# A change to a kernel

A Trainium2 kernel in raw Bass. Each change is traced through the code before it is run; then its result is given, and at the end why.

## The inputs

From the reference program:

~~~python
D_MODEL = 1024
BATCH = 1
SEQ = 2048
DEPTH = 1
CTX_LEN = 256
GRID_W = 64
CONV_WIDTH = 512
HGRN_WIDTH = 512
MIX_WIDTH = CONV_WIDTH + HGRN_WIDTH
HGRN_HEAD_DIM = 128
HGRN_HEADS = HGRN_WIDTH // HGRN_HEAD_DIM
CONV_K = 31
CONV_PAD = (CONV_K - 1) // 2
CHUNK = 64
N_EXPERTS = 16
EXPERT_FF = D_MODEL
CAPACITY_FACTOR = 2
N_MOD = 6
EPS = 1e-6
OFF_CONV_A = 0
OFF_CONV_B = OFF_CONV_A + CONV_WIDTH
OFF_Q = OFF_CONV_B + CONV_WIDTH
OFF_I = OFF_Q + HGRN_WIDTH
OFF_FF = OFF_I + HGRN_WIDTH
OFF_FB = OFF_FF + HGRN_WIDTH
OFF_G = OFF_FB + HGRN_WIDTH
IN_COLS = OFF_G + HGRN_WIDTH
kernel_name = 'hymba_conformer_hgrn2_ecmoe_dit'
_drawn_inputs = setup_inputs
def setup_inputs(seed: int = 0) -> dict:
    key = jax.random.key(seed)
    ks = jax.random.split(key, 21)
    f32 = jnp.float32
    def nrm(k, shape, scale):
        return jax.random.normal(k, shape, f32) * scale
    return {
        'x': nrm(ks[0], (BATCH, SEQ, D_MODEL), 1.0),
        'c': nrm(ks[1], (BATCH, D_MODEL), 1.0),
        'ctx': nrm(ks[2], (BATCH, CTX_LEN, D_MODEL), 1.0),
        'c_ctx': nrm(ks[3], (D_MODEL,), 1.0),
        'ada_w': nrm(ks[4], (DEPTH, D_MODEL, N_MOD * D_MODEL), D_MODEL ** -0.5),
        'ada_b': nrm(ks[5], (DEPTH, N_MOD * D_MODEL), 0.02),
        'norm1_g': 1.0 + nrm(ks[6], (DEPTH, D_MODEL), 0.02),
        'w_in': nrm(ks[7], (DEPTH, D_MODEL, IN_COLS), D_MODEL ** -0.5),
        'conv_taps': nrm(ks[8], (DEPTH, CONV_K, CONV_WIDTH), CONV_K ** -0.5),
        'conv_bias': nrm(ks[9], (DEPTH, CONV_WIDTH), 0.02),
        'conv_ln_g': 1.0 + nrm(ks[10], (DEPTH, CONV_WIDTH), 0.02),
        'conv_ln_b': nrm(ks[11], (DEPTH, CONV_WIDTH), 0.02),
        'hgrn_lb_logits': nrm(ks[12], (DEPTH + 1, 2, HGRN_WIDTH), 0.5),
        'hgrn_norm_g': 1.0 + nrm(ks[13], (DEPTH, HGRN_WIDTH), 0.02),
        'w_out': nrm(ks[14], (DEPTH, MIX_WIDTH, D_MODEL), MIX_WIDTH ** -0.5),
        'norm2_g': 1.0 + nrm(ks[15], (DEPTH, D_MODEL), 0.02),
        'router_w': nrm(ks[16], (DEPTH, D_MODEL, N_EXPERTS), D_MODEL ** -0.5),
        'w_gate': nrm(ks[17], (DEPTH, N_EXPERTS, D_MODEL, EXPERT_FF), D_MODEL ** -0.5),
        'w_up': nrm(ks[18], (DEPTH, N_EXPERTS, D_MODEL, EXPERT_FF), D_MODEL ** -0.5),
        'w_down': nrm(ks[19], (DEPTH, N_EXPERTS, EXPERT_FF, D_MODEL), EXPERT_FF ** -0.5),
        'final_g': 1.0 + nrm(ks[20], (D_MODEL,), 0.02),
    }
def setup_inputs(seed=0):
    import zlib
    import numpy as np
    out = dict(_drawn_inputs(seed))
    spreads = {}
    factors = {'ctx': 6.908,
     'c_ctx': 5.569,
     'norm1_g': 2.703,
     'conv_bias': 16.882,
     'conv_ln_g': 34.736,
     'conv_ln_b': 38.463,
     'hgrn_norm_g': 13.742,
     'final_g': 8.747,
     'norm2_g': 8.0}
    for name, (base, spread) in spreads.items():
        noise = np.random.default_rng([zlib.crc32(name.encode()), seed]).standard_normal(out[name].shape)
        drawn = base * np.exp(spread * noise) if base else spread * noise
        out[name] = __import__('jax').numpy.asarray(drawn.astype(out[name].dtype))
    for name, factor in factors.items():
        out[name] = (out[name] * factor).astype(out[name].dtype)
    return out
~~~

## The kernel

This version passes the check below. Parts that the changes do not touch are left out, as marked.

~~~python
from contextlib import ExitStack
import concourse.bass as bass
from concourse import mybir
F32 = mybir.dt.float32
BF16 = mybir.dt.bfloat16
I32 = mybir.dt.int32
U32 = mybir.dt.uint32
ACT = mybir.ActivationFunctionType
ALU = mybir.AluOpType
AX = mybir.AxisListType
P = 128
D = 1024
# ... lines 13 to 565 left out
def heads_stage(nc, K, I, scr):
# ... lines 567 to 605 left out
    with nc.cleanup_on_exit(), ExitStack() as ctx:
# ... lines 607 to 677 left out
        def there(i, prev, cur, nxt):
            return prev if i < 0 else cur if i < NU else nxt
        def due(h, i, after, prev, cur):
            if cur and 0 <= i - after < NSEG:
                return [(h, i - after)]
            if prev and 0 <= i + NU - after < NSEG:
                return [(h - 1, i + NU - after)]
            return []
        with nc.Block() as block:
            @block.sync
            def _(sp):
# ... lines 689 to 722 left out
                def one(h, prev, cur, nxt):
                    if nxt:
                        load_w(h + 1)
                    if prev:
# ... lines 727 to 736 left out
            def _(pool):
# ... lines 738 to 792 left out
                def one(h, prev, cur, nxt):
                    for i in steps(cur):
                        if there(i + 1, prev, cur, nxt):
                            decay_k(h, i + 1)
                        for r, j in due(h, i, 10, prev, cur):
                            normed(r, j)
                        if there(i + 2, prev, cur, nxt):
                            keep(h, i + 2)
                        for r, j in due(h, i, 12, prev, cur):
                            low(r, j)
                heads(pool, one)
            @block.scalar
            def _(act):
                wait(act, lb_ok, 1)
                nc.scalar.activation(lbd[:], lbd[:], ACT.Tanh, scale=0.5).then_inc(lb_ok, 1)
                def split(h, d):
                    wait(act, w_in[d], h * 16 + 16)
                    wait(act, pj_ps, U(h, d - 1))
                    nc.scalar.activation(whi[:, d], wst[:, d], ACT.Copy).then_inc(w_hi, 1)
                def gate(h, i):
                    h, i = at(h, i)
                    p, n = i % 2, size(i)
                    wait(act, pj_ps, U(h, i) + 1)
                    wait(act, kk_ok, U(h, i - 1))
                    wait(act, lf_ok, U(h, i - 1))
                    nc.scalar.activation(G[:, p, 0:n], pj[:, 0:n], ACT.Tanh, scale=0.5).then_inc(th_ok, 1)
                def logs(h, i):
                    h, i = at(h, i)
                    p, n = i % 2, size(i)
                    wait(act, f_ok, U(h, i) + 1)
                    wait(act, at_ps, X(h, i - 1))
                    wait(act, qi_ok, X(h, i - 1))
                    nc.scalar.activation(E[:, p, 0:n], G[:, p, 0:n], ACT.Ln).then_inc(lf_ok, 1)
                def exps(h, i):
                    h, i = at(h, i)
                    p, n, nt = i % 2, size(i), tiles(i)
                    real = UNITS[i][1] >= 0
                    wait(act, d_ok, U(h, i) + 1)
                    if real:
                        nc.scalar.activation(E[:, p, 0:n], B[:, p, 0:n], ACT.Exp).then_inc(ee_ok, 1)
                        wait(act, ee_ok, X(h, i) + 1)
                    nc.scalar.activation(B[:, p, 0:n], B[:, p, 0:n], ACT.Exp, scale=-1.0).then_inc(eb_ok, 1)
                    wait(act, s_ok, U(h, i) + 1)
                    wait(act, kd_ok, U(h, i - 1))
                    wait(act, kx_ok, X(h, i - 1) * 3)
                    wait(act, qi_ok, X(h, i - 1))
                    wait(act, ch_ok, C(h, i - 1))
                    w = SMW if real else 9
                    nc.scalar.activation(se[:, p, 0:nt, 0:w], sm[:, p, 0:nt, 0:w], ACT.Exp).then_inc(es_ok, 1)
                def turn(h, i):
                    h, i = at(h, i)
                    p, n = i % 2, size(i)
                    wait(act, kt_ps, U(h, i) + 1)
                    wait(act, u_ps, U(h, i - 1))
                    nc.scalar.activation(KT[:, p, 0:n], pk[:, 0:n], ACT.Copy).then_inc(kt_ok, 1)
                def squares(r, j):
                    wait(act, o_ok, r * NX + AFTER - 1 + j)
                    if j >= 2:
                        wait(act, ms_ps, r * NSEG + j - 1)
                    nc.scalar.activation(sqb[:, j % 2], of[:, j], ACT.Square).then_inc(osq_ok, 1)
                def mean_log(r, j):
                    wait(act, ms_ps, r * NSEG + j + 1)
                    if j >= 2:
                        wait(act, y_ok, r * NSEG + j - 1)
                    nc.scalar.activation(rsb[:, j % 2], pm[:], ACT.Ln, bias=K["eps"][:, 0:1]).then_inc(ln_ok, 1)
                def inverse_root(r, j):
                    wait(act, ln_ok, r * NSEG + j + 1)
                    nc.scalar.activation(rsb[:, j % 2], rsb[:, j % 2], ACT.Exp, scale=-0.5).then_inc(rs_ok, 1)
                def half_tanh(r, j):
                    wait(act, g_in, r * 16 + 16)
                    if j >= 2:
                        wait(act, hm_ok, r * NSEG + j - 1)
                    nc.scalar.activation(tg[:, j % 2], gT[:, seg(j)], ACT.Tanh, scale=0.5).then_inc(tg_ok, 1)
                def cast(r, j):
                    wait(act, hm_ok, r * NSEG + j + 1)
                    wait(act, m_out[j % 2], r * 64 + 32 * (j // 2) + 16)
                    nc.scalar.activation(mh[:, j % 2], of[:, j], ACT.Copy).then_inc(hmh_ok, 1)
                split(0, 0)
                split(0, 1)
                gate(0, 0)
                logs(0, 0)
                gate(0, 1)
# ... lines 875 to 903 stand in the diff
                wait(dve, hpar_in, 48)
                wait(dve, m_out[0], 16)
                wait(dve, m_out[1], 16)
                nc.vector.tensor_tensor(lbd[:], lbr[:, 0], lbr[:, 1], ALU.subtract).then_inc(lb_ok, 1)
                wait(dve, lb_ok, 2)
                nc.vector.tensor_scalar(gh[:], lbd[:], -0.25, 0.25, ALU.mult, ALU.add).then_inc(lb_ok, 1)
                nc.vector.tensor_scalar(gb[:], lbd[:], 0.25, 0.75, ALU.mult, ALU.add).then_inc(lb_ok, 1)
                nc.vector.tensor_scalar(ng[:], ng[:], 0.5, None, ALU.mult).then_inc(lb_ok, 1)
                wait(dve, lb_ok, 5)
                wait(dve, msk_ok, 5)
                def split(h, d):
                    wait(dve, w_hi, h * 2 + d + 1)
                    nc.vector.tensor_tensor(wlo[:, d], wst[:, d], whi[:, d], ALU.subtract).then_inc(w_lo, 1)
                def constants(h, d):
                    nc.vector.tensor_copy(lh[:, d, 0:1], gh[:, d, bass.ds(h, 1)]).then_inc(hd_ok, 1)
                    nc.vector.tensor_copy(lh[:, d, 1:2], gb[:, d, bass.ds(h, 1)]).then_inc(hd_ok, 1)
                def forget(h, i):
                    h, i = at(h, i)
                    p, n, d = i % 2, size(i), UNITS[i][0]
                    wait(dve, th_ok, U(h, i) + 1)
                    if i < 2:
                        wait(dve, hd_ok, h * 4 + 2 * i + 2)
                    nc.vector.tensor_scalar(G[:, p, 0:n], G[:, p, 0:n], lh[:, d, 0:1], lh[:, d, 1:2], ALU.mult,
                                            ALU.add).then_inc(f_ok, 1)
                def sums(h, i):
                    h, i = at(h, i)
                    p, n, nt, d = i % 2, size(i), tiles(i), UNITS[i][0]
                    mid, end = (CH // 2 - 1, P - 1) if d == 0 else (CH // 2, 0)
                    wait(dve, lf_ok, U(h, i) + 1)
                    wait(dve, kh_ok, U(h, i - 1))
                    way = slice(0, n) if d == 0 else slice(n - 1, None, -1)
                    nc.vector.tensor_tensor_scan(B[:, p, way], segm[:, 0:n], E[:, p, way], 0.0, ALU.mult, ALU.add)\
                        .then_inc(b_ok, 1)
                    b4 = B[:, p, 0:n].rearrange("p (t b j) -> p t b j", b=BLK, j=CH)
                    b3 = B[:, p, 0:n].rearrange("p (t j) -> p t j", j=P)
                    s3 = sm[:, p, 0:nt]
                    wait(dve, b_ok, 3 * U(h, i) + 1)
                    wait(dve, es_ok, U(h, i - 1))
                    nc.vector.tensor_copy(s3[:, :, 0:4], b4[:, :, :, mid]).then_inc(b_ok, 1)
                    nc.vector.tensor_copy(s3[:, :, 8:9], b3[:, :, end:end + 1]).then_inc(b_ok, 1)
                    wait(dve, b_ok, 3 * U(h, i) + 3)
                    nc.vector.tensor_tensor(b4, b4, s3[:, :, 0:4].unsqueeze(3).broadcast_to([P, nt, BLK, CH]),
                                            ALU.subtract).then_inc(d_ok, 1)
                    ins = nc.vector.tensor_tensor(s3[:, :, 4:8], s3[:, :, 8:9].broadcast_to([P, nt, BLK]), s3[:, :, 0:4],
                                                  ALU.subtract)
                    if UNITS[i][1] >= 0:
                        for to, j0, count, c in cross(d):
                            ins = nc.vector.tensor_tensor(s3[:, :, c:c + count],
                                                          s3[:, :, to:to + 1].broadcast_to([P, nt, count]),
                                                          s3[:, :, j0:j0 + count], ALU.subtract)
                    ins.then_inc(s_ok, 1)
                def decay_q(h, i):
                    h, i = at(h, i)
                    s = UNITS[i][1]
                    if s < 0:
                        return
                    wait(dve, ee_ok, X(h, i) + 1)
                    wait(dve, q_in[s], h * 16 + 16)
                    nc.vector.tensor_tensor(E[:, i % 2], qT[:, s * SEG:(s + 1) * SEG], E[:, i % 2], ALU.mult)\
                        .then_inc(qh_ok, 1)
                def decay_q_start(h, i):
                    h, i = at(h, i)
                    p = i % 2
                    if UNITS[i][1] < 0:
                        return
                    wait(dve, qh_ok, X(h, i) + 1)
                    wait(dve, es_ok, U(h, i) + 1)
                    wait(dve, o_ps, X(h, i - 1))
                    b4 = lambda t: t[:, p].rearrange("p (t b j) -> p t b j", b=BLK, j=CH)
                    nc.vector.tensor_tensor(b4(QI), b4(E), se[:, p, :, 0:4].unsqueeze(3).broadcast_to([P, ST, BLK, CH]),
                                            ALU.mult).then_inc(qi_ok, 1)
                def mask(h, i):
                    h, i = at(h, i)
                    if UNITS[i][1] < 0:
                        return
                    if isinstance(h, int) and h == 0 and i == 2:
                        wait(dve, zero_ok, 3)
                    wait(dve, at_ps, X(h, i) + 1)
                    wait(dve, o_ps, X(h, i - 1))
                    nc.vector.memset(flag[:], 0.0)
                    nc.vector.copy_predicated(AT[:, i % 2], msk[:, UNITS[i][0]].bitcast(U32), pat[:]).then_inc(at_ok, 1)
                def chain(h, i):
                    p, d = i % 2, UNITS[i][0]
                    done = C(h, i) + 1
                    wait(dve, o_ps, X(h, i - 1))
                    wait(dve, ch_ok, C(h, i))
                    if UNITS[i][1] < 0:
                        nc.vector.memset(S[:, d, 0, :], 0.0).then_inc(ch_ok, 1)
                    else:
                        nc.vector.tensor_copy(S[:, d, 0, :], S[:, d, tiles(i - 2), :]).then_inc(ch_ok, 1)
                    wait(dve, u_ps, U(h, i) + 1)
                    wait(dve, es_ok, U(h, i) + 1)
                    for n, t in enumerate(order(i)):
                        wait(dve, ch_ok, done + n)
                        nc.vector.scalar_tensor_tensor(S[:, d, n + 1, :], S[:, d, n, :], se[:, p, t, 8:9],
                                                       pu[p][:, t * P:(t + 1) * P], ALU.mult, ALU.add).then_inc(ch_ok, 1)
                def collect(h, i):
                    h, i = at(h, i)
                    s = UNITS[i][1]
                    if s < 0:
                        return
                    sl = oT[:, s * SEG:(s + 1) * SEG]
                    wait(dve, o_ps, X(h, i) + 1)
                    if first[i]:
                        nc.vector.tensor_copy(sl, po[i % 2][:]).then_inc(o_ok, 1)
                    else:
                        j = READ.index(s)
                        wait(dve, o_ok, X(h, i))
                        if j == 0:
                            wait(dve, hml_ok, h * NSEG)
                        nc.vector.tensor_tensor(of[:, j], sl, po[i % 2][:], ALU.add).then_inc(o_ok, 1)
                def gated(r, j):
                    wait(dve, tg_ok, r * NSEG + j + 1)
                    nc.vector.scalar_tensor_tensor(tg[:, j % 2], tg[:, j % 2], 1.0, gT[:, seg(j)], ALU.add, ALU.mult)\
                        .then_inc(sg_ok, 1)
                def read(r, j):
                    if j == 0:
                        nc.vector.tensor_copy(ngh[:], ng[:, bass.ds(r, 1)]).then_inc(ng_ok, 1)
                    n = r * NSEG + j + 1
                    wait(dve, y_ok, n)
                    wait(dve, sg_ok, n)
                    wait(dve, ng_ok, r + 1)
                    nc.vector.scalar_tensor_tensor(of[:, j], of[:, j], ngh[:, 0:1], tg[:, j % 2], ALU.mult, ALU.mult)\
                        .then_inc(hm_ok, 1)
                for d in range(2):
                    constants(0, d)
                    split(0, d)
# ... lines 1031 to 1054 stand in the diff
                            constants(h + 1, i - 7)
                heads(dve, one)
            @block.tensor
            def _(pe):
                def project(h, i, mm):
                    h, i = at(h, i)
                    d, n, t0 = UNITS[i][0], size(i), tok0(i)
                    k = mm // 3
                    if mm == 0:
                        wait(pe, w_lo, h * 2 + d + 1)
                        wait(pe, th_ok, U(h, i))
                    w = (whi, whi, wlo)[mm % 3][:, d, k, :]
                    x = K[("hhi", "hlo", "hhi")[mm % 3]][:, k, t0:t0 + n]
                    ins = nc.tensor.matmul(pj[:, 0:n], w, x, start=(mm == 0), stop=(mm == 3 * KD - 1))
                    if mm == 3 * KD - 1:
                        ins.then_inc(pj_ps, 1)
                def transposes(h, i):
                    h, i = at(h, i)
                    p = i % 2
                    wait(pe, kd_ok, U(h, i) + 1)
                    wait(pe, kt_ok, U(h, i))
                    for t in range(tiles(i)):
                        last = nc.tensor.transpose(pk[:, t * P:(t + 1) * P], KK[:, p, t * P:(t + 1) * P], K["ident"][:])
                    last.then_inc(kt_ps, 1)
                def score(h, i, n):
                    h, i = at(h, i)
                    p = i % 2
                    if UNITS[i][1] < 0:
                        return
                    if n == 0:
                        wait(pe, qh_ok, X(h, i) + 1)
                        wait(pe, kx_ok, X(h, i) * 3 + 3)
                        wait(pe, at_ok, X(h, i))
                    ins = nc.tensor.matmul(pat[:, n * CH:(n + 1) * CH], KX[:, p, n * P:(n + 1) * P],
                                           E[:, p, n * CH:(n + 1) * CH], start=True, stop=True)
                    if n == ST * BLK - 1:
                        ins.then_inc(at_ps, 1)
                def update(h, i, t):
                    p, v0 = i % 2, tok0(i) // P
                    if t >= tiles(i):
                        return
                    if t == 0:
                        wait(pe, kt_ok, U(h, i) + 1)
                        wait(pe, ch_ok, C(h, i - 1))
                        if UNITS[i][1] < 0:
                            wait(pe, vc_in, h * 16 + 16)
                        else:
                            wait(pe, v_in[UNITS[i][1]], h * 16 + 16)
                    ins = nc.tensor.matmul(pu[p][:, t * P:(t + 1) * P], KT[:, p, t * P:(t + 1) * P], v[:, v0 + t, :],
                                           start=True, stop=True)
                    if t == tiles(i) - 1:
                        ins.then_inc(u_ps, 1)
                def output(h, i, mm):
                    h, i = at(h, i)
                    p, d, v0 = i % 2, UNITS[i][0], tok0(i) // P
                    if UNITS[i][1] < 0:
                        return
                    if mm == 0:
                        wait(pe, at_ok, X(h, i) + 1)
                        wait(pe, qi_ok, X(h, i) + 1)
                        wait(pe, o_ok, X(h, i - 1))
                        wait(pe, ch_ok, C(h, i + 1))
                    if mm < ST:
                        nc.tensor.matmul(po[p][:, mm * P:(mm + 1) * P], v[:, v0 + mm, :], AT[:, p, mm * P:(mm + 1) * P],
                                         start=(mm == 0), stop=False, skip_group_check=True)
                    else:
                        n = mm - ST
                        t = order(i)[n]
                        ins = nc.tensor.matmul(po[p][:, t * P:(t + 1) * P], S[:, d, n, :], QI[:, p, t * P:(t + 1) * P],
                                               start=False, stop=(n == ST - 1), skip_group_check=True)
                        if n == ST - 1:
                            ins.then_inc(o_ps, 1)
                def mean(r, j):
                    wait(pe, osq_ok, r * NSEG + j + 1)
                    wait(pe, ln_ok, r * NSEG + j)
                    nc.tensor.matmul(pm[:], K["mean_p"][:], sqb[:, j % 2], start=True, stop=True).then_inc(ms_ps, 1)
                for i in range(3):
                    for mm in range(3 * KD):
                        project(0, i, mm)
                transposes(0, 0)
                def one(h, prev, cur, nxt):
# ... lines 1136 to 1148 stand in the diff
                        if near:
                            transposes(h, i + 1)
                        for n in range(ST * BLK):
                            if ahead and n < 12:
                                project(h, i + 3, 12 + n)
                            if near:
                                score(h, i + 1, n)
                heads(pe, one)
def outproj_stage(nc, K, I, scr):
    with nc.cleanup_on_exit(), ExitStack() as ctx:
        m = Mem(nc, ctx)
        wst = m.sb("owst", [P, 2, KD, SEG])
        whi = m.sb("owhi", [P, KD, D], BF16)
        wlo = m.sb("owlo", [P, KD, D], BF16)
        rw = m.sb("rw", [P, KD, NE])
        mrow = m.sb("mrow", [P, 3, D])
        xt = m.sb("xt", [P, 2, D])
        mx = m.sb("mx", [P, 2, 2, KD, P], BF16)
        t1 = m.sb("t1", [P, 2, D])
        x1 = m.sb("x1", [P, 2, D])
        junk = m.sb("ojunk", [P, D])
        st = m.sb("st", [P, 2, 4])
        h2 = m.sb("h2", [P, 2, D])
        row32 = m.sb("row", [P, 2, ROWW], I32)
        row = row32[:].bitcast(BF16)
        prob = row32[:, :, D:ROWW].bitcast(F32)
        h2T = m.sb("h2T", [P, D])
        nm = m.sb("nm", [P, 2, 4])
        pe_ = m.sb("pexp", [P, 2, NE])
        pT = m.sb("pT", [NE, T])
        pout = [m.ps(f"pout{i}", [P, 2, SEG]) for i in range(2)]
        ptp = m.ps("ptp", [P, 2, SEG])
        plg = m.ps("plg", [P, SEG])[:, 0:NE]
        ppt = m.ps("ppt", [P, SEG])[0:NE, 0:P]
        w_in, w_hi, w_lo, r_in = m.sems("ow_in", 4), m.sem("ow_hi"), m.sem("ow_lo"), m.sem("or_in")
        x_in, m_in = m.sems("ox_in", 2), m.sems("om_in", 2)
        out_ps, t1_ok, x1_ok, ss_ok, sd_ok, rs_ok, hn_ok, h2_ok = (
            m.sems("oo_ps", 2), m.sems("ot1", 2), m.sems("ox1", 2), m.sems("oss", 2), m.sems("osd", 2),
            m.sems("ors", 2), m.sems("ohn", 2), m.sems("oh2", 2))
        hi_ok, lo_ok, tp_ps, tp_ok, lg_ps, mx_ok, ex_ok, ri_ok, pr_ok, pt_ps, pt_ok = (
            m.sems("ohi", 2), m.sems("olo", 2), m.sems("otp", 2), m.sems("otc", 2), m.sems("olg", 2), m.sems("omx", 2),
            m.sems("oex", 2), m.sems("ori", 2), m.sems("opr", 2), m.sems("oppt", 2), m.sems("optc", 2))
        x1_out, row_out = m.sems("x1_out", 2), m.sems("orow_out", 2)
        pT_out = m.sem("pT_out")
        wv = I["w_out"][0].rearrange("(k p) n -> p k n", p=P)
        def piece(w):
            return w // 2, slice(w % 2 * KD // 2, (w % 2 + 1) * KD // 2)
        def steps(engine, step):
            def two(i):
                step(i * 2 + 2, 0, i + 1, (True, True, True))
                step(i * 2 + 3, 1, i + 1, (True, True, True))
            step(0, 0, 0, (True, False, False))
            step(1, 1, 0, (True, True, False))
            peeled(engine, NT // 2 - 1, two)
            step(NT, 0, NT // 2, (False, True, True))
            step(NT + 1, 1, NT // 2, (False, False, True))
        def tile_rows(ap, t):
            return ap[bass.ds(t * P, P), :]
        with nc.Block() as block:
            @block.sync
            def _(sp):
                def load_mixed(t, p, n):
                    wait(sp, out_ps[p], n)
                    sp.dma_start(mx[:, p], scr["mixed"][bass.ds(t, 1), :, :, :, :].rearrange("t p a c j -> (t p) a c j"))\
                        .then_inc(m_in[p], 16)
                for w in range(4):
                    c, ks = piece(w)
                    sp.dma_start(wst[:, c, ks], wv[:, ks, c * SEG:(c + 1) * SEG]).then_inc(w_in[w], 16)
                    if w == 1:
                        for t in range(2):
                            load_mixed(t, t, 0)
                sp.dma_start(rw[:], I["router_w"][0].rearrange("(k p) e -> p k e", p=P)).then_inc(r_in, 16)
                for j, r in enumerate((0, 2, 1)):
                    sp.dma_start(mrow[:, j], scr["modrows"][2 * r:2 * r + 2, :].rearrange("a n -> (a n)")
                                 .partition_broadcast(P)).then_inc(r_in, 16)
                def load_x(t, p, n):
                    wait(sp, x1_ok[p], n)
                    sp.dma_start(xt[:, p], tile_rows(I["x"][0], t)).then_inc(x_in[p], 16)
                def store_x1(t, p, n):
                    wait(sp, x1_ok[p], n + 1)
# ... lines 1229 to 1346 left out
            def _(pe):
                def project(p, n, c):
                    if isinstance(n, int) and n == 0:
                        wait(pe, w_lo, 2 * c + 2)
                    if c == 0:
                        wait(pe, m_in[p], n * 16 + 16)
                        wait(pe, t1_ok[p], n)
                    last = triple(nc, pout[p][:, c, :], [
                        (mx[:, p, 0, k, :], mx[:, p, 1, k, :], whi[:, k, c * SEG:(c + 1) * SEG],
                         wlo[:, k, c * SEG:(c + 1) * SEG]) for k in range(KD)])
                    if c == 1:
                        last.then_inc(out_ps[p], 1)
# ... lines 1359 to 1378 left out
                def step(t, p, n, have):
                    if have[0]:
                        project(p, n, 0)
                    if have[2]:
                        logits(p, n - 1)
                    if have[0]:
                        project(p, n, 1)
# ... lines 1386 to 1424 left out
        before = m.sb("before", [P, P])
# ... lines 1426 to 1553 left out
def moe_stage(nc, K, I, scr, EW, out):
    NB, NS, HALVES, HEAD_START = EW.NB, EW.NS, EW.HALVES, EW.HEAD_START
    wst, whi, wlo, w_in, w_hi, w_lo = EW.st, EW.hi, EW.lo, EW.loaded, EW.hi_ok, EW.lo_ok
    with nc.cleanup_on_exit(), ExitStack() as ctx:
# ... lines 1558 to 1575 left out
        gate = m.sb("gate", [P, 2])
# ... lines 1577 to 1609 left out
        with nc.Block() as block:
# ... lines 1611 to 1755 left out
            def _(dve):
# ... lines 1757 to 1798 left out
                def weigh(e, s, c):
# ... lines 1800 to 1804 left out
                    nc.vector.scalar_tensor_tensor(ysb[:, s, c * SEG:(c + 1) * SEG], pd[q % 2][:], gate[:, s:s + 1],
# ... lines 1806 to 1833 left out
                def body(e, nxt):
                    wait(dve, got, e * 32 + 32)
                    wait(dve, y_ok, e * 4)
                    nc.vector.tensor_scalar(gate[:], probs[:, :, bass.ds(e + D, 1)]
# ... lines 1838 to 1931 left out
def build(nc, I, out, debug=False):
# ... lines 1933 to 1943 left out
    with ExitStack() as whole:
# ... lines 1945 to 1958 left out
        with ExitStack() as mixer:
            mm = Mem(nc, mixer)
            K["hhi"] = mm.sb("hhi", [P, KD, TC + T], BF16)
            K["hlo"] = mm.sb("hlo", [P, KD, TC + T], BF16)
# ... lines 1963 to 1990 left out
~~~

## The check

Each version is built for the chip and then run in the instruction-level simulator with its race detector on. The run must end, and the outputs must be finite and agree with the reference within bounds. A version can fail by a data race, a semaphore race, a deadlock, NaN or inf, wrong values, a read of memory that it has not written, or a refusal by the build. The simulator fills memory that was never written with NaN and refuses most reads of bytes that still belong to an earlier tile. The race detector takes semaphore waits and drains, with what follows from them, as order. Queue order serves between TensorE's matmuls and transposes, except in the row-tile case below; on another engine it does not order a compute instruction's write after an earlier compute instruction's read, whatever the distance. It also counts as data races, when nothing orders them, two engines on one PSUM bank and 32-partition quadrant, reads included; two matmuls from different row tiles of one tiling mode into one bank and quadrant; and two Pool instructions in which different Q7 cores both read or both write the same 16 partitions, the cores being counted from each operand's start partition. A wait on an engine's compute instruction covers its earlier compute instructions. Most reads of SBUF or PSUM bytes last written under another tensor's name are refused, padding included.

## Change 1, to the kernel above

~~~diff
--- before.py
+++ after.py
@@ -875,29 +875,30 @@
                 exps(0, 0)
                 logs(0, 1)
                 turn(0, 0)
+                exps(0, 1)
                 gate(0, 2)
                 def one(h, prev, cur, nxt):
                     for i in steps(cur):
                         for r, j in due(h, i, 9, prev, cur):
                             squares(r, j)
-                        if there(i + 1, prev, cur, nxt):
-                            exps(h, i + 1)
-                        for r, j in due(h, i, 10, prev, cur):
-                            inverse_root(r, j)
                         if there(i + 2, prev, cur, nxt):
                             logs(h, i + 2)
                         for r, j in due(h, i, 9, prev, cur):
                             mean_log(r, j)
                         if there(i + 1, prev, cur, nxt):
                             turn(h, i + 1)
-                        if there(i + 3, prev, cur, nxt):
-                            gate(h, i + 3)
+                        if there(i + 2, prev, cur, nxt):
+                            exps(h, i + 2)
                         for r, j in due(h, i, 10, prev, cur):
-                            half_tanh(r, j)
+                            inverse_root(r, j)
                         for r, j in due(h, i, 11, prev, cur):
                             cast(r, j)
                         if nxt and i in (6, 7):
                             split(h + 1, i - 6)
+                        for r, j in due(h, i, 10, prev, cur):
+                            half_tanh(r, j)
+                        if there(i + 3, prev, cur, nxt):
+                            gate(h, i + 3)
                 heads(act, one)
             @block.vector
             def _(dve):
@@ -1031,24 +1032,27 @@
                 forget(0, 0)
                 sums(0, 0)
                 forget(0, 1)
+                sums(0, 1)
                 def one(h, prev, cur, nxt):
                     for i in steps(cur):
+                        if cur:
+                            mask(h, i)
                         if there(i + 1, prev, cur, nxt):
-                            sums(h, i + 1)
+                            decay_q(h, i + 1)
                         if there(i + 2, prev, cur, nxt):
                             forget(h, i + 2)
-                        if cur:
-                            mask(h, i)
-                            chain(h, i)
-                        if there(i + 1, prev, cur, nxt):
-                            decay_q(h, i + 1)
-                            decay_q_start(h, i + 1)
                         if i - 2 < (NU if cur else 0) and there(i - 2, prev, cur, nxt):
                             collect(h, i - 2)
+                        if cur:
+                            chain(h, i)
+                        if there(i + 2, prev, cur, nxt):
+                            sums(h, i + 2)
+                        if there(i + 1, prev, cur, nxt):
+                            decay_q_start(h, i + 1)
+                        for r, j in due(h, i, 11, prev, cur):
+                            read(r, j)
                         for r, j in due(h, i, 10, prev, cur):
                             gated(r, j)
-                        for r, j in due(h, i, 11, prev, cur):
-                            read(r, j)
                         if nxt and i in (6, 7):
                             split(h + 1, i - 6)
                         if nxt and i in (7, 8):
@@ -1136,13 +1140,13 @@
                     for i in steps(cur):
                         ahead = there(i + 3, prev, cur, nxt)
                         for mm in range(12):
-                            if ahead:
-                                project(h, i + 3, mm)
                             if mm < ST:
                                 if cur:
                                     update(h, i, mm)
                             elif i - 1 < (NU if cur else 0) and there(i - 1, prev, cur, nxt):
                                 output(h, i - 1, mm - ST)
+                            if ahead:
+                                project(h, i + 3, mm)
                         for r, j in due(h, i, 9, prev, cur):
                             mean(r, j)
                         near = there(i + 1, prev, cur, nxt)
~~~

### Trace

1. The diff, hunk by hunk.
- ACT prologue: `exps(0, 1)` added before `gate(0, 2)` (B, sm, se; `eb_ok`, `es_ok`).
- ACT step: `exps` moves from unit i+1 to i+2, after `turn`; `inverse_root`, `half_tanh` and `gate` move later (rsb, tg, G).
- DVE prologue: `sums(0, 1)` added (B, sm; `b_ok`, `d_ok`, `s_ok`).
- DVE step: `mask` first, then `decay_q(i+1)`, `forget(i+2)`, `collect(i-2)`, `chain(i)`, `sums(i+2)`, `decay_q_start(i+1)`, `read`, `gated`.
- PE step: `update`/`output` precede `project` within each mm (banks pu, po, pj).

2. Prologue: can `exps(0, 1)` block? It waits `d_ok` 2, from `sums(0, 1)`, which waits `lf_ok` 2 from `logs(0, 1)`, earlier on ACT. That needs `f_ok` 2 from `forget(0, 1)`, ahead of the new `sums`. The reuse waits have count 0. `turn(0, 0)` needs `transposes(0, 0)`, after three projections; `project(0, 2)` needs `th_ok` 2 and `gate(0, 1)` is already issued. No cycle here among the printed lines.

3. Step 0 of head 0: `forget(2)` takes `th_ok` from `gate(0, 2)`. `chain(0)` needs `update(0)`, which needs `turn(0, 0)`. `sums(2)` needs `logs(2)`, which needs `forget(2)`. `exps(2)` then needs `sums(2)`. `mask`, `decay_q` and `collect` do nothing yet.

4. Middle step 5: do ACT and DVE deadlock? `mask(5)` needs `score(5)` from PE step 4. `decay_q(6)` needs `ee_ok` from `exps(6)`, ACT step 4. `forget(7)` needs `gate(7)`, ACT step 4. `collect(3)` needs `output(3)`, PE step 4. `chain(5)` needs `update(5)`, whose `turn(5)` was ACT step 4. `sums(7)` needs `logs(7)`, early in ACT step 5, fed by `forget(7)`. `exps(7)` follows. `decay_q_start(6)` waits `o_ps` through unit 4: `output(4)` in PE step 5 needs `mask(4)`, `decay_q_start(4)` and `chain(4)`, all earlier. `turn(6)` needs `transposes(6)`, whose `kd_ok` comes from Pool `decay_k(6)`, fed by `exps(6)` a step earlier. The chain is acyclic; Pool's own waits inside `decay_k` and `keep` are left out.

5. Does `exps(i+2)` overwrite live se, B or E? For unit 7 it shares slot 1 with unit 5. `wait(act, ch_ok, C(h, i - 1))` covers `chain(5)`, which stands before `sums(7)`; `kd_ok`, `kx_ok` and `qi_ok` cover units through 5. E: `logs(7)` waits `at_ps` and `qi_ok` through unit 5. B: `sums(7)` waits `kh_ok` through unit 5, and follows `mask(5)` (score, hence `kx_ok`) and `chain(5)` (hence `kd_ok`). sm: `es_ok` covers `exps(5)`. Each old reader precedes.

6. Are DVE writes after DVE reads still ordered? `constants(h+1, 0)` at step 7 rewrites lh[:, 0], read by `forget(8)` at step 6. `sums(8)` waits `lf_ok`, and `logs(8)` waited `f_ok`. Likewise `sums(9)` in step 7 covers `forget(9)` for `constants(h+1, 1)` in step 8. For S, `chain` waits `ch_ok` at C(h, i) and `o_ps` through i-2, covering copy and readers. AT in `mask(i)`: `o_ps` covers `output(i-2)`. Ordered by semaphore in all three.

7. Does putting `read` before `gated` starve it? `read(j)` runs at step 11+j and `gated(j)` at 10+j, so `sg_ok` n was met a step earlier; the `gated` now behind it has the other tg slot. `half_tanh(j)` follows `cast(j-1)`, which needs `read(j-1)` in the same step, ahead of `gated(j)`. `read(j-1)` needs Pool `normed(j-1)`, a step earlier. It proceeds.

8. `mean_log(j+1)` now precedes `inverse_root(j)`: rsb slots differ. Slot reuse is held by `y_ok` for j-2. `inverse_root` asks for ln_ok j+1, already met in order. Pool's `normed` at step i waits for `inverse_root` behind `exps(i+2)`, and thus delays `keep(i+2)`; `exps(i+2)` needs only `decay_k` through i, and `transposes(i+1)` needs `decay_k(i+1)`, which Pool issues before `normed`.

9. PE: ST is 4 by the printed arithmetic of 12 slots, so updates take mm 0–3 and outputs 4–11. `project(i+3, 0)` needs `gate(i+2)`, ACT step i-1. `output(i-1)` needs `collect(i-3)`, DVE step i-1. Could `start` flags clash? The Trainium skill's PSUM page says a first matmul clears bits across its bank, but pj, pu and po are separate names, and no group's own order changes. Their allocation is left out and unchanged.

10. Head edge: at step 7 `project(h+1, 0)` needs `w_lo` from DVE `split` in step 6, fed by ACT `split` in step 6 after unit 8 was projected in PE step 5; this assumes ten units, as the printed offsets suggest. In the tail, `there` drops absent units and negative collects belong to prev.

11. Weighing: no operand or arithmetic changes. The riskiest new access is `exps(i+2)` writing se in the slot that `chain(i)` reads; `wait(act, ch_ok, C(h, i - 1))` closes it. The forecast is a pass, with the hidden Pool waits as residue.

Verdict before the run: it passes the check (chance of passing: 88 in 100).

### Result

The version passed the check. It also gave the right result on a Trainium2 chip.

## Why change 1 passed

A near version deadlocked:

~~~text
DeadlockException: Deadlock detected!
simulate(): machine quiescent with 42 timeline(s) still parked — deadlock:
  core 0 I-13574: parked on SemWait { wait: SyncWait { sync_type: semaphore, id: 155, ant_name: Some("hml_ok"), wait_mode: sem_ge_reg, wait_value: None, wait_reg: Some("SP_tmp_4217") }, receive_overhead_ns: 0 }
  core 0 I-13601: parked on SemWait { wait: SyncWait { sync_type: semaphore, id: 153, ant_name: Some("hm_ok"), wait_mode: sem_ge_reg, wait_value: None, wait_reg: Some("Activation_tmp_5240") }, receive_overhead_ns: 4 }
[cut]
~~~

From that version to this one:

~~~diff
--- before.py
+++ after.py
@@ -1050,8 +1050,8 @@
                         if there(i + 1, prev, cur, nxt):
                             decay_q_start(h, i + 1)
+                        for r, j in due(h, i, 11, prev, cur):
+                            read(r, j)
                         for r, j in due(h, i, 10, prev, cur):
                             gated(r, j)
-                        for r, j in due(h, i, 11, prev, cur):
-                            read(r, j)
                         if nxt and i in (6, 7):
                             split(h + 1, i - 6)
~~~

The change puts `half_tanh` behind `cast` on the Activation queue. At step 10+j that queue therefore runs `cast(j-1)` first, which waits `hm_ok` for `read(j-1)`, and only then issues `half_tanh(j)`, the source of `tg_ok` for `gated(j)`.

On the Vector queue `read(j-1)` and `gated(j)` fall in the same step. The new order runs `for r, j in due(h, i, 11, prev, cur):` with `read(r, j)` ahead of `gated(r, j)`. So `read(j-1)` needs from other queues only what an earlier step supplied, `cast(j-1)` gets its count, `half_tanh(j)` runs and `gated(j)` follows.

The near version ran `gated` first. For j=1, `gated(1)` waited for `half_tanh(1)`, which sat behind `cast(0)`, which waited for `read(0)`, which sat behind `gated(1)`. The printed message has Activation parked on `hm_ok`, likely in `cast`, and SP parked on `hml_ok`, likely downstream; the Vector line is cut.

The deciding rule comes from the code: two in-order queues must not each put the wait ahead of the instruction the other queue needs. In the kernel before the change `gated` also came before `read`, but `half_tanh` came before `cast`, which broke the cycle.

The trace in hindsight. Step 7 decided it: it follows `half_tanh(j)` to `cast(j-1)`, on to `read(j-1)` in the same step, and finds that ahead of `gated(j)`. This is exactly the pair the near version swaps. 

Step 11 ranks the write of `se` as riskiest. That access is held by `wait(act, ch_ok, C(h, i - 1))`, while the near run broke in the step 7 order.

Steps 4, 5 and 8 lean on Pool waits that are left out, step 9 on unprinted bank allocation, and step 10 on an assumed ten units. The pass settles these doubts for the checker on this version; the chip run separately gave the right result.

To carry over. When a reorder moves a producer behind a waiting instruction on one in-order queue, as `half_tanh` behind `cast` here, check on the other queue that the instruction releasing that wait precedes the consumer of the moved producer, at the loop indices where they meet.
